# A change to a kernel

A Trainium2 kernel in raw Bass. Each change is traced through the code before it is run; then its result is given, and at the end why.

## The inputs

From the reference program:

~~~python
D_MODEL = 1024
BATCH = 1
SEQ = 256
DEPTH = 2
DEC_BATCH = 1
DEC_SEQ = 256
PAST_LEN = 128
N_EVEN = (DEPTH + 1) // 2
N_ODD = DEPTH // 2
ALPHA = (2.0 * DEPTH) ** 0.25
BETA = (8.0 * DEPTH) ** -0.25
LN_EPS = 1e-5
D_FF = 2816
CONV_W = 4
CONV_PAD_LEFT = 2
ML_WIDTH = D_MODEL
ML_HEADS = 4
ML_DH = ML_WIDTH // ML_HEADS
ML_QKV_BLOCK = 4
ML_NBLK = ML_WIDTH // ML_QKV_BLOCK
ML_CHUNK = 128
LRU_WIDTH = D_MODEL
LRU_BLOCKS = 16
LRU_BDIM = LRU_WIDTH // LRU_BLOCKS
LRU_C = 8.0
HG_HEADS = 8
HG_DH = 128
HG_WIDTH = HG_HEADS * HG_DH
HG_CHUNK = 16
RET_HEADS = 4
RET_DK = 256
RET_DV = 256
RET_QK_WIDTH = RET_HEADS * RET_DK
RET_WIDTH = RET_HEADS * RET_DV
RET_CHUNK = 128
ROPE_BASE = 10000.0
EVEN_SIZES = [ML_WIDTH, ML_WIDTH, LRU_WIDTH, LRU_WIDTH]
ODD_SIZES = [HG_WIDTH] * 5 + [RET_QK_WIDTH, RET_QK_WIDTH, RET_WIDTH, RET_WIDTH]
EVEN_IN = sum(EVEN_SIZES)
ODD_IN = sum(ODD_SIZES)
kernel_name = 'hybrid_bidir_mlstm_rglru_hgrn2_retnet_encoder'
~~~

The reference program's inputs, by name, type and shape:

~~~text
x_prompt: float32 [1, 256, 1024]
x_sample: float32 [1, 256, 1024]
ffn_a_w_in: float32 [2, 1024, 5632]
ffn_a_w_out: float32 [2, 2816, 1024]
ffn_b_w_in: float32 [2, 1024, 5632]
ffn_b_w_out: float32 [2, 2816, 1024]
ln_g: float32 [2, 3, 1024]
ln_b: float32 [2, 3, 1024]
ev_w_in: float32 [1, 1024, 4096]
ev_w_out: float32 [1, 2048, 1024]
ml_conv_w: float32 [1, 4, 1024]
ml_conv_b: float32 [1, 1024]
ml_wq: float32 [1, 256, 4, 4]
ml_wk: float32 [1, 256, 4, 4]
ml_wv: float32 [1, 256, 4, 4]
ml_w_ig: float32 [1, 2, 3072, 4]
ml_b_ig: float32 [1, 2, 4]
ml_w_fg: float32 [1, 2, 3072, 4]
ml_b_fg: float32 [1, 2, 4]
ml_norm_g: float32 [1, 1024]
lru_conv_w: float32 [1, 4, 1024]
lru_conv_b: float32 [1, 1024]
lru_w_a: float32 [1, 2, 16, 64, 64]
lru_b_a: float32 [1, 2, 1024]
lru_w_x: float32 [1, 2, 16, 64, 64]
lru_b_x: float32 [1, 2, 1024]
lru_lambda: float32 [1, 2, 1024]
od_w_in: float32 [1, 1024, 9216]
od_w_out: float32 [1, 2048, 1024]
hg_lb_logits: float32 [2, 1024]
hg_norm_g: float32 [1, 1024]
ret_norm_g: float32 [1, 1024]
~~~

## The kernel

This version passes the check below. Parts that the changes do not touch are left out, as marked.

~~~python
from contextlib import ExitStack
import concourse.bass as bass
import numpy as np
from concourse import mybir
F32 = mybir.dt.float32
F32R = mybir.dt.float32r
U8 = mybir.dt.uint8
ALU = mybir.AluOpType
ACT = mybir.ActivationFunctionType
P = 128
SEQS, L = 2, 256
T = SEQS * L
SB = L // P
NB = SEQS * SB
D = 1024
KD = D // P
FF = 2816
FT = FF // P
KH = FT // 2
DEPTH = 2
ALPHA = (2.0 * DEPTH) ** 0.25
EPS = 1e-5
IN_SLOTS, OUT_SLOTS = 2 * FT, 2 * KD
EV_SLOTS, OD_SLOTS = 4 * KD, 9 * KD
NH = 4
HT = 2
HG = 8
LEVELS = 7
PAD = 3
AHEAD = (1, 3, 5, 6)
VEC = {}
for _name, _n in (("ln_g", 6 * KD), ("ln_b", 6 * KD), ("ml_cw", 4 * KD), ("ml_cb", KD), ("ml_g", KD),
                  ("lru_cw", 4 * KD), ("lru_cb", KD), ("b_a", 2 * KD), ("b_x", 2 * KD), ("lam", 2 * KD),
                  ("lb", 2 * KD), ("hg_g", KD), ("ret_g", KD)):
    VEC[_name] = sum(n for _, n in VEC.values()), _n
NV = sum(n for _, n in VEC.values())
CON = {}
# ... lines 38 to 40 left out
NC = sum(n for _, n in CON.values())
NO = 2 * L + NH * 3 * P
def build(nc, a):
    off = [(nc.sbuf_base + 63) // 64 * 64]
    def at(name, shape, dt, where):
        return nc.alloc_sbuf_tensor_at(name, shape, dt, offset=where)
    def size(shape, dt):
        n = 1
        for s in shape[1:]:
            n *= s
        return (n * (1 if dt == U8 else 4) + 31) // 32 * 32
    def sb(name, shape, dt=F32, area=off):
        t = at("sb_" + name, shape, dt, area[0])
        area[0] += size(shape, dt)
        assert area[0] <= nc.sbuf_usable_end, (name, area[0], nc.sbuf_usable_end)
        return t
    x = sb("x", [P, KD, T])
    xh = sb("xh", [P, KD, T], F32R)
    xl = sb("xl", [P, KD, T], F32R)
# ... lines 60 to 64 left out
    pmask = sb("pmask", [P, LEVELS, P], U8)
    w4 = sb("w4", [P, 3, KD, 4])
    wg = sb("wg", [P, 3 * KD, 4, NH])
    gb = sb("gb", [NH, 4])
    sel = sb("sel", [NH, NH, P])
    sp = sb("sp", [P, 3, 2 * KD])
    hbias = sb("hbias", [P, 4 * KD])
    lb = sb("lb", [P, 3, KD])
    gT = sb("gT", [P, 2, NB, NH])
    odd_area = [off[0]]
    odc = sb("odc", [P, NO], F32, odd_area)
    ev_area = [off[0]]
    negM = sb("negM", [NH, 2, T], F32, ev_area)
    thr = sb("thr", [NH, 2, T], F32, ev_area)
    free = max(odd_area[0], ev_area[0])
    fa = [free]
    hh = sb("hh", [P, FT, T], F32R, fa)
    hl = sb("hl", [P, FT, T], F32R, fa)
    sg = sb("sg", [P, 2, T], F32, fa)
    hf = sb("hf", [P, 2, T], F32, fa)
    sq = at("sb_sq", [P, KD, T], F32, free)
    mask_f = at("sb_mask_f", [P, LEVELS, P], F32, fa[0] - LEVELS * P * 4)
    ma = [free]
    yhA = sb("yhA", [P, KD, T], F32R, ma)
    ylA = sb("ylA", [P, KD, T], F32R, ma)
    yB = ma[0]
    yhB = sb("yhB", [P, KD, T], F32R, ma)
# ... lines 92 to 133 left out
    TA = sb("TA", [P, 3, T], F32, ha)
    TB = sb("TB", [P, 3, T // 2], F32, ha)
    Lo = sb("Lo", [P, 2, T], F32, ha)
    Up = sb("Up", [P, 2, T], F32, ha)
    KQ = sb("KQ", [P, 2, 2, T], F32, hy)
# ... lines 139 to 155 left out
    rrec = sb("rrec", [P, T], F32, ra)
    def cn(name):
        o, n = CON[name]
        return con[:, o:o + n]
    def vc(name, i, n=1):
        return vec[:, bass.ds(VEC[name][0] + i, n)]
    ident, tri = cn("ident"), cn("tri")
    cos, sin = odc[:, 0:L], odc[:, L:2 * L]
    def seqs(ap):
        return ap.rearrange("p (s t) -> p s t", s=SEQS)
    def blocks(ap):
        return ap.rearrange("p (b t) -> p b t", b=NB)
    def halves(ap, B):
        v = ap.rearrange("p r (n two b) -> p r n two b", two=2, b=B)
        return v[:, :, :, 0, :], v[:, :, :, 1, :]
    def spread(ap, B):
        return ap[:, :, :, None].to_broadcast([P, 2, T // (2 * B), B])
    with ExitStack() as ctx:
        ps = ctx.enter_context(nc.psum_tensor("ps", [P, 8, T], F32))
        def sem(name):
            return ctx.enter_context(nc.semaphore("s_" + name))
        const_in, odd_in, x_in, out_done = sem("const_in"), sem("odd_in"), sem("x_in"), sem("out_done")
        raw_in, bd_in = [sem("raw_in0"), sem("raw_in1")], [sem("bd_in0"), sem("bd_in1")]
        hi_done, lo_done, w_used = sem("hi_done"), sem("lo_done"), sem("w_used")
        prep_d, prep_a = sem("prep_d"), sem("prep_a")
        step_done = sem("step_done")
        y_done, mean_mm, cen_done, sq_done = sem("y_done"), sem("mean_mm"), sem("cen_done"), sem("sq_done")
        var_mm, var_in, rstd_done = sem("var_mm"), sem("var_in"), sem("rstd_done")
        x_done, xh_done, xl_done = sem("x_done"), sem("xh_done"), sem("xl_done")
        silu_done, glu_done, h_done = sem("silu_done"), sem("glu_done"), sem("h_done")
        um_zero, u_ev, c_lin, c_done, bd_done = sem("um_zero"), sem("u_ev"), sem("c_lin"), sem("c_done"), sem("bd_done")
        q_mm, k_mm, v_mm, q_ev, k_ev, v_ev = (sem(n) for n in ("q_mm", "k_mm", "v_mm", "q_ev", "k_ev", "v_ev"))
        vt_mm, vt_ev, gates_mm, gtok_ev, rows_mm = (sem(n) for n in ("vt_mm", "vt_ev", "gates_mm", "gtok_ev", "rows_mm"))
        rows_a, g_done, marg_done, thr_done, gT_mm, gT_ev = (
            sem(n) for n in ("rows_a", "g_done", "marg_done", "thr_done", "gT_mm", "gT_ev"))
# ... lines 191 to 212 left out
        stages = []
        for kind in kinds:
            n0 = sum(own[k] + OUT_SLOTS for k, _, _ in stages)
            stages.append((kind, n0, sum(k == "ffn" for k, _, _ in stages)))
        MIX_EVEN, MIX_ODD = NH + KD, HG + NH
        class Slot:
            def __init__(self, n0, i, per, j):
                self.half, self.par = n0 // 2 + (per // 2) * i + j // 2, j % 2
                self.n = 2 * self.half + self.par
        block = ctx.enter_context(nc.Block())
        @block.sync
        def _(sync):
            def load(src, kt, sl):
                sync.wait_ge(hi_done, sl.n + 1)
                sync.wait_ge(lo_done, sl.n + 1)
                sync.dma_start(raw[:, sl.par, 0:kt * P], src).then_inc(raw_in[sl.par], 16)
            def stream(w, first, n, kt, n0):
                with sync.Fori(0, n // 2) as i:
                    for j in range(2):
                        load(slot_of(w, first + 2 * i + j), kt, Slot(n0, i, 2, j))
            def slot_of(w, n):
                return w[bass.ds(n, 1), :, :].rearrange("a p c -> (a p) c")
            sync.dma_start(x[:], a["x_in"].rearrange("k p t -> p k t")).then_inc(x_in, 16)
            for kind, n0, fi in stages:
                if kind == "ffn":
                    stream(a["w_in"], fi * IN_SLOTS, IN_SLOTS, KD, n0)
                    stream(a["w_out"], fi * OUT_SLOTS, OUT_SLOTS, KH, n0 + IN_SLOTS)
                elif kind == "even":
                    stream(a["w_ev"], 0, 2 * KD, KD, n0)
                    with sync.Fori(0, KD // 2) as i:
                        for j in range(2):
                            for h in range(2):
                                load(slot_of(a["w_ev"], 2 * KD + 4 * i + 2 * j + h), KD,
                                     Slot(n0 + 2 * KD, i, 4, 2 * j + h))
                            sync.wait_ge(lzero, 1)
                            sync.wait_ge(lg_mm, 8 * i + 1)
                            for b in range(2):
                                sync.dma_start(
                                    lbd[64 * b:64 * b + 64, j, :, 64 * b:64 * b + 64],
                                    a["w_lru"][bass.ds(4 * i + 2 * j + b, 1), :, :, :].rearrange(
                                        "a c g d -> (a c) g d")).then_inc(bd_in[j], 16)
                    stream(a["w_evo"], 0, OUT_SLOTS, KD, n0 + EV_SLOTS)
                else:
                    sync.wait_ge(mix_done, MIX_EVEN)
                    sync.dma_start(odc[:], a["odc"]).then_inc(odd_in, 16)
                    stream(a["w_od"], 0, OD_SLOTS, KD, n0)
                    stream(a["w_odo"], 0, OUT_SLOTS, KD, n0 + OD_SLOTS)
            sync.wait_ge(x_done, KD * len(stages))
            sync.dma_start(a["out"].rearrange("k p t -> p k t"), x[:]).then_inc(out_done, 16)
            sync.wait_ge(out_done, 16)
        @block.gpsimd
        def _(pool):
            pool.sem_inc(lo_done, 2)
            pool.sem_inc(lix_done, 1)
            for t, name in ((con, "con"), (vec, "vec"), (mask_f, "pmask"), (w4, "w4"), (wg, "wg"), (gb, "gb"), (sel, "sel")):
                pool.dma_start(t[:], a[name]).then_inc(const_in, 16)
            def lo(kt, sl):
                pool.wait_ge(hi_done, sl.n + 3)
                n = kt * P
                pool.tensor_tensor(wl[:, sl.par, 0:n], raw[:, sl.par, 0:n], wh[:, sl.par, 0:n].bitcast(F32),
                                   ALU.subtract).then_inc(lo_done, 1)
            def los(n, kt, n0):
                with pool.Fori(0, n // 2) as i:
                    for j in range(2):
                        lo(kt, Slot(n0, i, 2, j))
            for kind, n0, fi in stages:
                if kind == "ffn":
                    los(IN_SLOTS, KD, n0)
                    los(OUT_SLOTS, KH, n0 + IN_SLOTS)
                elif kind == "even":
                    los(2 * KD, KD, n0)
                    with pool.Fori(0, KD) as t:
                        for j in range(2):
                            lo(KD, Slot(n0 + 2 * KD, t, 2, j))
                        pool.wait_ge(lt_done, 4 * t + 5)
                        pool.wait_ge(mix_done, NH + t)
                        x_ = lx[:].rearrange("p s t -> p (s t)")[:, None, :].to_broadcast([P, 2, T])
                        pool.tensor_tensor(lix[:], th[:, 1, :, :], x_, ALU.mult).then_inc(lix_done, 1)
                        pool.wait_ge(lix_done, 2 * t + 2)
                        pool.tensor_tensor(lix[:], lix[:], x_, ALU.add).then_inc(lix_done, 1)
                    los(OUT_SLOTS, KD, n0 + EV_SLOTS)
                else:
                    los(OD_SLOTS, KD, n0)
                    los(OUT_SLOTS, KD, n0 + OD_SLOTS)
        @block.tensor
        def _(pe):
            pe.sem_inc(w_used, 2)
            for s in (lg_mm, rvt_mm, a_pv, a_diag_mm):
                pe.sem_inc(s, 1)
            def proj(bank, kt, sl, rh, rl, start=True, stop=True):
                pe.wait_ge(hi_done, sl.n + 3)
                pe.wait_ge(lo_done, sl.n + 3)
                out = ps[:, bank, :]
                for k in range(kt):
                    w_h, w_l = (w[:, sl.par, k * P:k * P + P] for w in (wh, wl))
                    pe.matmul(out, w_l, rh(k), start=start and k == 0, stop=False)
                    pe.matmul(out, w_h, rl(k), start=False, stop=False)
                    mm = pe.matmul(out, w_h, rh(k), start=False, stop=stop and k == kt - 1)
                mm.then_inc(w_used, 1)
            def of_x(bank, sl):
                proj(bank, KD, sl, lambda k: xh[:, k, :], lambda k: xl[:, k, :])
            def ffn_in(fi, n0):
                with pe.Fori(0, FT // 2) as i:
                    for b in range(2):
                        pe.wait_ge(glu_done, FT * fi + 2 * i + b + 1)
                        of_x(2 * b, Slot(n0, i, 4, 2 * b))
                        of_x(2 * b + 1, Slot(n0, i, 4, 2 * b + 1))
            def out_phase(ln, n0, kt, parts):
                pe.matmul(ps[:, 6, :], zeros, x0, start=True, stop=False, skip_group_check=True)
                with pe.Fori(0, KD // 2) as i:
                    for b in range(2):
                        pe.wait_ge(y_done, KD * ln + 2 * i + b + 1)
                        for kh, (rh, rl) in enumerate(parts):
                            proj(4 + b, kt, Slot(n0, i, 4, 2 * b + kh), rh, rl, start=kh == 0, stop=kh == 1)
                    for b in range(2):
                        pe.wait_ge(y_done, KD * ln + 2 * i + b + 3)
                        pe.matmul(ps[:, 6, :], cn("mean_d"),
                                  x[:, bass.ds(2 * i + b, 1), :].rearrange("p a t -> p (a t)"),
                                  start=False, stop=False, skip_group_check=True)
                pe.matmul(ps[:, 6, :], zeros, x0, start=False, stop=True, skip_group_check=True).then_inc(mean_mm, 1)
            zeros = cn("zeros")
            x0 = x[:, 0, :]
            def norm_var(ln):
                for k in range(KD):
                    pe.wait_ge(sq_done, KD * ln + k + 1)
                    mm = pe.matmul(ps[:, 7, :], cn("mean_d"), sq[:, k, :], start=k == 0, stop=k == KD - 1)
                mm.then_inc(var_mm, 1)
            def head_mean(c, bank, src, banked):
                pe.wait_ge(hv_done, c + 1)
                banked()
                for z in range(HT):
                    mm = pe.matmul(ps[:, bank, :], cn("mean_256"), src[:, z, :], start=z == 0, stop=z == HT - 1)
                mm.then_inc(hmean_mm, 1)
            def head_var(c, bank, src):
                pe.wait_ge(hsq_done, c + 1)
                for z in range(HT):
                    mm = pe.matmul(ps[:, bank, :], cn("mean_256"), src(z), start=z == 0, stop=z == HT - 1)
                mm.then_inc(hvar_mm, 1)
            def even(n0):
                for t in range(KD + 2):
# ... lines 353 to 374 left out
                    if 1 <= t <= KD:
# ... lines 376 to 378 left out
                        if m >= 1:
                            pe.wait_ge(q_ev, m)
                        pe.matmul(ps[:, 2, :], bd[:, 0, :], cc[:, m % 2, :], start=True, stop=True).then_inc(q_mm, 1)
                        if m >= 1:
                            pe.wait_ge(k_ev, m)
# ... lines 384 to 454 left out
                def lru(i, j):
                    t = 2 * i + j
                    pe.wait_ge(lu_ev, t + 1)
                    of_x(0, Slot(n1, i, 4, 2 * j))
                    pe.wait_ge(gelu_done, t + 1)
                    of_x(1, Slot(n1, i, 4, 2 * j + 1))
                    pe.wait_ge(lx_done, t + 1)
                    pe.wait_ge(bd_in[j], 32 * (i + 1))
                    for g in range(4):
                        pe.wait_ge(lt_done, 4 * t + 1)
                        pe.matmul(ps[:, 2 + g, :], lbd[:, j, g, :], lx[:].rearrange("p s t -> p (s t)"),
                                  start=True, stop=True).then_inc(lg_mm, 1)
# ... lines 467 to 473 left out
                def front(h):
                    pe.wait_ge(a_i, h + 1)
                    for b_ in range(NB):
                        mm = pe.transpose(ps[:, 3, b_ * P:(b_ + 1) * P], hi_[:, b_ * P:(b_ + 1) * P], ident)
                    mm.then_inc(a_vt_mm, 1)
                def diag(h):
                    pe.wait_ge(a_kq, h + 1)
                    pe.wait_ge(a_off, h + 1)
                    for b_ in range(NB):
                        c = slice(b_ * P, (b_ + 1) * P)
                        mm = pe.matmul(ps[:, 5, c], ks[:, c], hq[:, c], start=True, stop=True)
                    mm.then_inc(a_diag_mm, 1)
# ... lines 486 to 488 left out
                    def nxt(k):
                        pe.wait_ge(*read[k])
                        of_x(hgrn_in[k], Slot(n0, i, 10, 5 * b + 5 + k))
# ... lines 492 to 540 left out
                    def slot(m, bank):
                        of_x(bank, Slot(n1, r, 8, m))
# ... lines 543 to 577 left out
                def turn_v(r, z):
                    pe.wait_ge(rv_ev, HT * r + z + 1)
                    pe.wait_ge(rvt_ev, HT * r + z + 1)
                    for b_ in range(NB):
                        mm = pe.transpose(ps[:, 5, b_ * P:(b_ + 1) * P], rv[:, b_ * P:(b_ + 1) * P], ident)
                    mm.then_inc(rvt_mm, 1)
# ... lines 584 to 588 left out
            for st, (kind, n0, fi) in enumerate(stages):
                pe.wait_ge(xl_done, KD * (st + 1))
                if kind == "ffn":
                    ffn_in(fi, n0)
                    pe.wait_ge(h_done, FT * (fi + 1))
                    out_phase(st, n0 + IN_SLOTS, KH, [
                        (lambda k: hh[:, k, :], lambda k: hl[:, k, :]),
                        (lambda k: hh[:, KH + k, :], lambda k: hl[:, KH + k, :])])
                else:
                    (even if kind == "even" else odd)(n0)
                    mixed += MIX_EVEN if kind == "even" else MIX_ODD
                    pe.wait_ge(mix_done, mixed)
                    out_phase(st, n0 + own[kind], KD, [
                        (lambda k: yhA[:, k, :], lambda k: ylA[:, k, :]),
                        (lambda k: yhB[:, k, :], lambda k: ylB[:, k, :])])
                norm_var(st)
        @block.scalar
        def _(act):
            def split(kt, sl):
                act.wait_ge(raw_in[sl.par], 16 * (sl.half + 1))
                act.wait_ge(w_used, sl.n + 1)
                act.activation(wh[:, sl.par, 0:kt * P], raw[:, sl.par, 0:kt * P], ACT.Copy).then_inc(hi_done, 1)
            def used(sl):
                act.wait_ge(w_used, sl.n + 3)
            def ffn(fi, n0, nxt):
                def tile(i, b, after):
                    split(KD, Slot(n0, i, 4, 2 * b + 1))
                    split(after, Slot(n0, i, 4, 2 * b + 2))
                    used(Slot(n0, i, 4, 2 * b))
                    act.wait_ge(glu_done, FT * fi + 2 * i + b + 1)
                    act.activation(sg[:, b, :], ps[:, 2 * b, :], ACT.Silu).then_inc(silu_done, 1)
                with act.Fori(0, FT // 2 - 1) as i:
                    tile(i, 0, KD)
                    tile(i, 1, KD)
                tile(FT // 2 - 1, 0, KD)
                tile(FT // 2 - 1, 1, KH)
                out_splits(n0 + IN_SLOTS, KH, nxt)
            def out_splits(n0, kt, nxt):
                with act.Fori(0, OUT_SLOTS // 2 - 1) as i:
                    split(kt, Slot(n0, i, 2, 1))
                    split(kt, Slot(n0, i, 2, 2))
                split(kt, Slot(n0, OUT_SLOTS // 2 - 1, 2, 1))
                if nxt:
                    split(KD, Slot(n0, OUT_SLOTS // 2 - 1, 2, 2))
            def layer_norm(ln):
                for k in range(KD):
                    act.wait_ge(cen_done, KD * ln + k + 1)
                    act.activation(sq[:, k, :], x[:, k, :], ACT.Square).then_inc(sq_done, 1)
                act.wait_ge(var_in, ln + 1)
                act.activation(sq[:, 1, :], sq[:, 0, :], ACT.Sqrt).then_inc(rstd_done, 1)
                if ln < len(stages) - 1:
                    halves_of_x(ln)
            def halves_of_x(ln):
                for k in range(KD):
                    act.wait_ge(x_done, KD * ln + k + 1)
                    act.activation(xh[:, k, :], x[:, k, :], ACT.Copy).then_inc(xh_done, 1)
            def head_square(c, src, dst):
                act.wait_ge(hcen_done, c + 1)
                act.activation(dst, src[:], ACT.Square).then_inc(hsq_done, 1)
            def head_rstd(c, r):
                act.wait_ge(hvar_in, c + 1)
                act.activation(r, r, ACT.Sqrt).then_inc(hrstd_done, 1)
            def even(n0):
                for t in range(KD + 2):
                    if t < KD:
# ... lines 654 to 657 left out
                        if t >= 2:
                            act.wait_ge(c_lin, t - 1)
                            act.wait_ge(v_mm, t - 1)
                        act.activation(um[:, t % 2, :, 2:2 + L], seqs(ps[:, t % 2, :]), ACT.Copy).then_inc(u_ev, 1)
                    if t >= 2:
                        m = t - 2
                        act.wait_ge(vt_mm, m + 1)
                        act.activation(vT[:, :, m * P:(m + 1) * P], blocks(ps[:, 5, :]), ACT.Copy).then_inc(vt_ev, 1)
                    if 1 <= t <= KD:
                        m = t - 1
                        act.wait_ge(q_mm, m + 1)
                        act.activation(q_all[:, m, :], ps[:, 2, :], ACT.Copy).then_inc(q_ev, 1)
                        act.wait_ge(k_mm, m + 1)
                        act.activation(k_all[:, m, :], ps[:, 3, :], ACT.Copy, scale=1.0 / 16.0).then_inc(k_ev, 1)
                        act.wait_ge(v_mm, m + 1)
                        act.activation(vf[:, m % 2, :], ps[:, 4, :], ACT.Copy).then_inc(v_ev, 1)
                    if t < KD:
                        act.wait_ge(c_lin, t + 1)
                        act.activation(seqs(cc[:, t % 2, :]), cv[:], ACT.Silu, bias=vc("ml_cb", t)).then_inc(c_done, 1)
                act.wait_ge(gates_mm, 1)
                act.activation(gtok[:].rearrange("p b y h -> p (b y h)"), ps[:, 6, 0:NB * 4 * NH],
                               ACT.Copy).then_inc(gtok_ev, 1)
                for d in range(2):
                    act.wait_ge(rows_mm, 2 * d + 2)
# ... lines 682 to 759 left out
                def front(i, b):
                    h = 2 * i + b
                    used(Slot(n0, i, 10, 5 * b))
                    act.wait_ge(a_diag_mm, h + 1)
                    act.activation(hq[:], ps[:, 0, :], ACT.Sigmoid).then_inc(a_sig, 1)
                    for d in range(2):
                        used(Slot(n0, i, 10, 5 * b + 1 + d))
                        act.activation(TA[:, d, :], ps[:, 1 + d, :], ACT.Sigmoid).then_inc(a_sig, 1)
                    used(Slot(n0, i, 10, 5 * b + 4))
                    act.wait_ge(mix_done, MIX_EVEN + h - 1)
                    act.activation(hgs[:, b % 2, :], ps[:, 4, :], ACT.Sigmoid).then_inc(a_sig, 1)
                    act.activation(hi_[:], ps[:, 3, :], ACT.Copy).then_inc(a_i, 1)
                def mix(i, b, more):
                    h = 2 * i + b
                    def ahead(k):
                        split(KD, Slot(n0, i, 10, 5 * b + 5 + k + 1))
# ... lines 776 to 807 left out
                    def sl(m):
                        return Slot(n1, r, 8, m)
# ... lines 810 to 867 left out
        def _(dve):
            steps = [0]
            def step(ins, n=None):
                steps[0] += 1
                ins.then_inc(step_done, 1)
                dve.wait_ge(step_done, steps[0] + loop[0])
            loop = [0]
            class passes:
                def __init__(self, var, n, per):
                    self.var, self.n, self.per = var, n, per
                def __enter__(self):
                    loop[0], self.at = self.per * self.var, steps[0]
                def __exit__(self, *_):
                    assert steps[0] - self.at == self.per, (steps[0] - self.at, self.per)
                    steps[0] += self.per * (self.n - 1)
                    loop[0] = 0
            def ffn(fi, n0):
                n_ = FT // 2
                with dve.Fori(0, n_) as i, passes(i, n_, 2):
                    for b in range(2):
                        j = 2 * i + b
                        dve.wait_ge(silu_done, FT * fi + j + 1)
                        dve.wait_ge(w_used, Slot(n0, i, 4, 2 * b + 1).n + 3)
                        dve.scalar_tensor_tensor(hf[:, b, :], sg[:, b, :], 0.5, ps[:, 2 * b + 1, :], ALU.mult,
                                                 ALU.mult).then_inc(glu_done, 1)
                        dve.wait_ge(glu_done, FT * fi + j + 3)
                        hh_j = hh[:, bass.ds(j, 1), :].rearrange("p a t -> p (a t)")
                        step(dve.tensor_copy(hh_j, hf[:, b, :]))
                        dve.tensor_tensor(hl[:, bass.ds(j, 1), :].rearrange("p a t -> p (a t)"), hf[:, b, :],
                                          hh_j.bitcast(F32), ALU.subtract).then_inc(h_done, 1)
            def residual(ln, n0):
                with dve.Fori(0, KD // 2) as i:
                    for b in range(2):
                        dve.wait_ge(w_used, Slot(n0, i, 4, 2 * b + 1).n + 3)
                        x_k = x[:, bass.ds(2 * i + b, 1), :].rearrange("p a t -> p (a t)")
                        dve.scalar_tensor_tensor(x_k, x_k, ALPHA, ps[:, 4 + b, :], ALU.mult,
                                                 ALU.add).then_inc(y_done, 1)
            def layer_norm(ln):
                dve.wait_ge(mean_mm, ln + 1)
                for k in range(KD):
                    dve.tensor_tensor(x[:, k, :], x[:, k, :], ps[:, 6, :], ALU.subtract).then_inc(cen_done, 1)
                dve.wait_ge(var_mm, ln + 1)
                step(dve.tensor_scalar(sq[:, 0, :], ps[:, 7, :], EPS, None, ALU.add))
                dve.reciprocal(sq[:, 0, :], sq[:, 0, :]).then_inc(var_in, 1)
                dve.wait_ge(rstd_done, ln + 1)
                for k in range(KD):
                    step(dve.tensor_tensor(x[:, k, :], x[:, k, :], sq[:, 1, :], ALU.mult))
                    dve.tensor_scalar(x[:, k, :], x[:, k, :], vc("ln_g", ln * KD + k), vc("ln_b", ln * KD + k),
                                      ALU.mult, ALU.add).then_inc(x_done, 1)
                    if k >= 1 and ln < len(stages) - 1:
                        low_of_x(ln + 1, k - 1)
                if ln < len(stages) - 1:
                    low_of_x(ln + 1, KD - 1)
            def low_of_x(n, k):
                dve.wait_ge(xh_done, KD * n + k + 1)
                dve.tensor_tensor(xl[:, k, :], x[:, k, :], xh[:, k, :].bitcast(F32), ALU.subtract).then_inc(xl_done, 1)
            def head_cen(c, bank, v):
                dve.wait_ge(hmean_mm, c + 1)
                dve.tensor_tensor(v[:], v[:], ps[:, bank, None, :].to_broadcast([P, HT, T]),
                                  ALU.subtract).then_inc(hcen_done, 1)
            def head_norm(c, bank, v, r, g, tile, z_, yh, yl):
                dve.wait_ge(hvar_mm, c + 1)
                step(dve.tensor_scalar(r, ps[:, bank, :], EPS, None, ALU.add))
                dve.reciprocal(r, r).then_inc(hvar_in, 1)
                dve.wait_ge(hrstd_done, c + 1)
                step(dve.tensor_tensor(v[:], v[:], r[:, None, :].to_broadcast([P, HT, T]), ALU.mult))
# ... lines 934 to 939 left out
                dve.tensor_tensor(yl[:, bass.ds(tile, HT), :], v[:], y_h.bitcast(F32),
                                  ALU.subtract).then_inc(mix_done, 1)
            def conv(src, dst, w, b, t):
                for j in range(4):
                    wj = vc(w, KD * j + t)
                    if j:
                        ins = dve.scalar_tensor_tensor(dst[:], src[:, :, j:j + L], wj, dst[:], ALU.mult, ALU.add)
                    elif b:
                        ins = dve.tensor_scalar(dst[:], src[:, :, 0:L], wj, vc(b, t), ALU.mult, ALU.add)
                    else:
                        ins = dve.tensor_scalar(dst[:], src[:, :, 0:L], wj, None, ALU.mult)
                    if j < 3:
                        step(ins)
                return ins
            def even(n0):
                dve.memset(um[:], 0.0).then_inc(um_zero, 1)
                for t in range(KD):
                    if t >= 1:
                        dve.wait_ge(v_mm, t)
                    for j in range(3):
                        ins = dve.tensor_tensor(bd[:, j, :].rearrange("p (b d) -> p b d", d=4),
                                                w4[:, j, t, None, :].to_broadcast([P, 32, 4]),
                                                cn("bd")[:, :, None].to_broadcast([P, 32, 4]), ALU.mult)
                    ins.then_inc(bd_done, 1)
                    dve.wait_ge(u_ev, t + 1)
                    if t >= 1:
# ... lines 966 to 970 left out
                def scan(dst, d0, d1, op0, op1):
                    for q in range(SEQS):
                        for d in range(2):
                            def way(t_):
                                return t_ if d == 0 else t_[:, ::-1]
                            c = slice(q * L, (q + 1) * L)
                            ins = dve.tensor_tensor_scan(way(dst[:, d, c]), way(d0(d, c)), way(d1(d, c)), 0.0, op0, op1)
                    return ins
# ... lines 979 to 1054 left out
            def odd(n0):
# ... lines 1056 to 1078 left out
                    def pred(l):
                        dve.copy_predicated(hat[:, 0, :, :], pmask[:, l, None, :].to_broadcast([P, NB, P]),
                                            blocks(ps[:, 6 - l % 2, :])).then_inc(a_pred, 1)
                        dve.wait_ge(a_pred, LEVELS * h + l + 1)
# ... lines 1083 to 1124 left out
                def rope(r, bank, dst, done, m):
                    dve.wait_ge(w_used, m.n + 3)
                    t1, t2 = seqs(ps[:, bank, :]), seqs(ps[:, bank + 1, :])
                    co, si = (v[:, None, :].to_broadcast([P, SEQS, L]) for v in (cos, sin))
                    for k, (t_, v) in enumerate(((t1, co), (t2, si), (t1, si), (t2, co))):
                        ins = dve.tensor_tensor(seqs(rt[:, k, :]), t_, v, ALU.mult)
                    step(ins)
                    dve.tensor_tensor(dst[:, 0, :], rt[:, 0, :], rt[:, 1, :], ALU.subtract)
                    dve.tensor_tensor(dst[:, 1, :], rt[:, 2, :], rt[:, 3, :], ALU.add).then_inc(done, 1)
                    dve.wait_ge(done, r + 1)
                dve.wait_ge(odd_in, 16)
                def ret(r):
# ... lines 1137 to 1142 left out
                    for st in range(SB):
                        decay = odc[:, bass.ds(2 * L + 3 * P * r + P * (1 - st), L)]
                        ins = dve.tensor_tensor(ratt[:, :, st, :], ps[:, 6:8, st * L:(st + 1) * L],
                                                decay[:, None, :].to_broadcast([P, SEQS, L]), ALU.mult)
                    ins.then_inc(ratt_done, 1)
                    for z in range(HT):
                        dve.wait_ge(rz_ev, HT * r + z + 1)
# ... lines 1150 to 1153 left out
                    ret(r)
            dve.sem_inc(glu_done, 2)
            dve.sem_inc(a_vin, 1)
            dve.sem_inc(y_done, 2)
            dve.wait_ge(const_in, 16 * 7)
            l0, l1 = vc("lb", 0, KD), vc("lb", KD, KD)
            step(dve.tensor_tensor(lb[:, 2, :], l0, l1, ALU.max))
            dve.tensor_copy(pmask[:], mask_f[:])
            dve.tensor_tensor(lb[:, 0, :], l0, lb[:, 2, :], ALU.subtract)
            dve.tensor_tensor(lb[:, 1, :], l1, lb[:, 2, :], ALU.subtract).then_inc(prep_d, 1)
            dve.tensor_scalar(hbias[:], vec[:, bass.ds(VEC["b_a"][0], 4 * KD)], 0.5, None, ALU.mult)
            dve.wait_ge(prep_a, 3)
            step(dve.tensor_scalar(sp[:, 2, :], vc("lam", 0, 2 * KD), -1.0, 0.0, ALU.mult, ALU.max))
            step(dve.tensor_tensor(sp[:, 0, :], sp[:, 2, :], sp[:, 1, :], ALU.add))
            dve.tensor_scalar(sp[:, 1, :], sp[:, 0, :], -4.0, None, ALU.mult)
            dve.tensor_scalar(sp[:, 2, :], sp[:, 0, :], 4.0, None, ALU.mult)
            dve.wait_ge(prep_a, 4)
            step(dve.tensor_tensor(lb[:, 2, :], lb[:, 0, :], lb[:, 1, :], ALU.add))
            step(dve.reciprocal(lb[:, 2, :], lb[:, 2, :]))
            step(dve.tensor_tensor(lb[:, 0, :], lb[:, 1, :], lb[:, 2, :], ALU.mult))
            step(dve.tensor_scalar(lb[:, 1, :], lb[:, 0, :], -1.0, 1.0, ALU.mult, ALU.add))
            for k in range(KD):
                low_of_x(0, k)
            for st, (kind, n0, fi) in enumerate(stages):
                if kind == "ffn":
                    ffn(fi, n0)
                elif kind == "even":
                    even(n0)
                else:
# ... lines 1183 to 1188 left out
    def put(name, v):
        o, n = CON[name]
        con[:, o:o + n] = v
# ... lines 1192 to 1212 left out
        def both(diff):
            fwd = np.where(diff >= 0, np.exp(np.minimum(diff * lg[h], 0.0)), 0.0)
            bwd = np.where(diff <= 0, np.exp(np.minimum(-diff * lg[NH - 1 - h], 0.0)), 0.0)
            return (fwd + bwd) / np.sqrt(HT * P)
# ... lines 1217 to 1220 left out
    def cols(w):
        return np.asarray(w).reshape(-1, P).T
    def slots(w, kh, tiles):
        k, m = w.shape
        w = w.reshape(kh, k // P // kh, P, m // P, P).transpose(3, 0, 2, 1, 4)[tiles]
        return w.reshape(len(tiles) * kh, P, -1)
    v = {k: np.asarray(w) for k, w in v.items()}
    x_in = np.concatenate([v["x_prompt"][0], v["x_sample"][0]], 0).T.reshape(KD, P, T)
# ... lines 1229 to 1252 left out
def kernel(**inputs):
    import concourse.bacc as bacc
    from concourse.bass_utils import run_bass_kernel_spmd
    arrays = _layout(inputs)
    nc = bacc.Bacc("TRN2", target_bir_lowering=False, num_devices=1)
    aps = {k: nc.dram_tensor(k, w.shape, mybir.dt.from_np(w.dtype), kind="ExternalInput").ap()
           for k, w in arrays.items()}
    aps["out"] = nc.dram_tensor("out", (KD, P, T), F32, kind="ExternalOutput").ap()
    build(nc, aps)
    r = run_bass_kernel_spmd(nc, [arrays], core_ids=[0])
    y = r.results[0]["out"].reshape(D, SEQS, L).transpose(1, 2, 0)
    return np.ascontiguousarray(y[0:1]), np.ascontiguousarray(y[1:2])
~~~

## The check

Each version is built for the chip and then run in the instruction-level simulator with its race detector on. The run must end, and the outputs must be finite and agree with the reference within bounds. A version can fail by a data race, a semaphore race, a deadlock, NaN or inf, wrong values, a read of memory that it has not written, or a refusal by the build. The simulator fills memory that was never written with NaN and refuses most reads of bytes that still belong to an earlier tile.

## Change 1, to the kernel above

~~~diff
--- before.py
+++ after.py
@@ -26,6 +26,7 @@
 HT = 2
 HG = 8
 LEVELS = 7
+POOL_SUBS = 3
 PAD = 3
 AHEAD = (1, 3, 5, 6)
 VEC = {}
@@ -68,6 +69,7 @@
     gb = sb("gb", [NH, 4])
     sel = sb("sel", [NH, NH, P])
     sp = sb("sp", [P, 3, 2 * KD])
+    act_one = sb("act_one", [P, 2])
     hbias = sb("hbias", [P, 4 * KD])
     lb = sb("lb", [P, 3, KD])
     gT = sb("gT", [P, 2, NB, NH])
@@ -82,7 +84,7 @@
     hl = sb("hl", [P, FT, T], F32R, fa)
     sg = sb("sg", [P, 2, T], F32, fa)
     hf = sb("hf", [P, 2, T], F32, fa)
-    sq = at("sb_sq", [P, KD, T], F32, free)
+    lt = at("sb_lt", [P, 4, T], F32, fa[0] - 4 * T * 4)
     mask_f = at("sb_mask_f", [P, LEVELS, P], F32, fa[0] - LEVELS * P * 4)
     ma = [free]
     yhA = sb("yhA", [P, KD, T], F32R, ma)
@@ -179,8 +181,9 @@
         hi_done, lo_done, w_used = sem("hi_done"), sem("lo_done"), sem("w_used")
         prep_d, prep_a = sem("prep_d"), sem("prep_a")
         step_done = sem("step_done")
-        y_done, mean_mm, cen_done, sq_done = sem("y_done"), sem("mean_mm"), sem("cen_done"), sem("sq_done")
+        y_done, mean_mm, sum_done, sq_done = sem("y_done"), sem("mean_mm"), sem("sum_done"), sem("sq_done")
         var_mm, var_in, rstd_done = sem("var_mm"), sem("var_in"), sem("rstd_done")
+        msq_done, m_done, sub_done = sem("msq_done"), sem("m_done"), sem("sub_done")
         x_done, xh_done, xl_done = sem("x_done"), sem("xh_done"), sem("xl_done")
         silu_done, glu_done, h_done = sem("silu_done"), sem("glu_done"), sem("h_done")
         um_zero, u_ev, c_lin, c_done, bd_done = sem("um_zero"), sem("u_ev"), sem("c_lin"), sem("c_done"), sem("bd_done")
@@ -271,18 +274,30 @@
                 n = kt * P
                 pool.tensor_tensor(wl[:, sl.par, 0:n], raw[:, sl.par, 0:n], wh[:, sl.par, 0:n].bitcast(F32),
                                    ALU.subtract).then_inc(lo_done, 1)
-            def los(n, kt, n0):
-                with pool.Fori(0, n // 2) as i:
-                    for j in range(2):
+            def los(n, kt, n0, last):
+                with pool.Fori(0, n // 2 - 1) as i:
+                    for j in range(1, 3):
                         lo(kt, Slot(n0, i, 2, j))
-            for kind, n0, fi in stages:
+                lo(kt, Slot(n0, n // 2 - 1, 2, 1))
+                if last:
+                    lo(last, Slot(n0, n // 2 - 1, 2, 2))
+            def low_of_x(n):
+                for k in range(KD):
+                    pool.wait_ge(xh_done, KD * n + k + 1)
+                    pool.tensor_tensor(xl[:, k, :], x[:, k, :], xh[:, k, :].bitcast(F32),
+                                       ALU.subtract).then_inc(xl_done, 1)
+            pool.wait_ge(x_in, 16)
+            low_of_x(0)
+            lo(KD, Slot(0, 0, 2, 0))
+            for st, (kind, n0, fi) in enumerate(stages):
+                more = st < len(stages) - 1
                 if kind == "ffn":
-                    los(IN_SLOTS, KD, n0)
-                    los(OUT_SLOTS, KH, n0 + IN_SLOTS)
+                    los(IN_SLOTS, KD, n0, KH)
+                    los(OUT_SLOTS, KH, n0 + IN_SLOTS, KD if more else 0)
                 elif kind == "even":
-                    los(2 * KD, KD, n0)
+                    los(2 * KD, KD, n0, KD)
                     with pool.Fori(0, KD) as t:
-                        for j in range(2):
+                        for j in range(1, 3):
                             lo(KD, Slot(n0 + 2 * KD, t, 2, j))
                         pool.wait_ge(lt_done, 4 * t + 5)
                         pool.wait_ge(mix_done, NH + t)
@@ -290,10 +305,16 @@
                         pool.tensor_tensor(lix[:], th[:, 1, :, :], x_, ALU.mult).then_inc(lix_done, 1)
                         pool.wait_ge(lix_done, 2 * t + 2)
                         pool.tensor_tensor(lix[:], lix[:], x_, ALU.add).then_inc(lix_done, 1)
-                    los(OUT_SLOTS, KD, n0 + EV_SLOTS)
+                    los(OUT_SLOTS, KD, n0 + EV_SLOTS, KD if more else 0)
                 else:
-                    los(OD_SLOTS, KD, n0)
-                    los(OUT_SLOTS, KD, n0 + OD_SLOTS)
+                    los(OD_SLOTS, KD, n0, KD)
+                    los(OUT_SLOTS, KD, n0 + OD_SLOTS, KD if more else 0)
+                pool.wait_ge(m_done, st + 1)
+                pool.wait_ge(sq_done, (KD - 1) * (st + 1))
+                for k in range(KD - POOL_SUBS, KD):
+                    pool.tensor_tensor(x[:, k, :], x[:, k, :], lt[:, 0, :], ALU.subtract).then_inc(sub_done, 1)
+                if more:
+                    low_of_x(st + 1)
         @block.tensor
         def _(pe):
             pe.sem_inc(w_used, 2)
@@ -318,25 +339,22 @@
                         of_x(2 * b, Slot(n0, i, 4, 2 * b))
                         of_x(2 * b + 1, Slot(n0, i, 4, 2 * b + 1))
             def out_phase(ln, n0, kt, parts):
-                pe.matmul(ps[:, 6, :], zeros, x0, start=True, stop=False, skip_group_check=True)
-                with pe.Fori(0, KD // 2) as i:
+                def tiles(i):
                     for b in range(2):
                         pe.wait_ge(y_done, KD * ln + 2 * i + b + 1)
                         for kh, (rh, rl) in enumerate(parts):
                             proj(4 + b, kt, Slot(n0, i, 4, 2 * b + kh), rh, rl, start=kh == 0, stop=kh == 1)
-                    for b in range(2):
-                        pe.wait_ge(y_done, KD * ln + 2 * i + b + 3)
-                        pe.matmul(ps[:, 6, :], cn("mean_d"),
-                                  x[:, bass.ds(2 * i + b, 1), :].rearrange("p a t -> p (a t)"),
-                                  start=False, stop=False, skip_group_check=True)
-                pe.matmul(ps[:, 6, :], zeros, x0, start=False, stop=True, skip_group_check=True).then_inc(mean_mm, 1)
-            zeros = cn("zeros")
-            x0 = x[:, 0, :]
-            def norm_var(ln):
-                for k in range(KD):
-                    pe.wait_ge(sq_done, KD * ln + k + 1)
-                    mm = pe.matmul(ps[:, 7, :], cn("mean_d"), sq[:, k, :], start=k == 0, stop=k == KD - 1)
-                mm.then_inc(var_mm, 1)
+                tiles(0)
+                for k in range(2):
+                    pe.wait_ge(y_done, KD * ln + k + 3)
+                    mm = pe.matmul(ps[:, 6, :], cn("mean_256"), x[:, k, :], start=k == 0, stop=k == 1)
+                mm.then_inc(mean_mm, 1)
+                with pe.Fori(1, KD // 2) as i:
+                    tiles(i)
+                pe.wait_ge(sum_done, (KD - 1) * (ln + 1))
+                pe.matmul(ps[:, 6, :], cn("mean_d"), lt[:, 0, :], start=True, stop=True).then_inc(mean_mm, 1)
+                pe.wait_ge(sq_done, (KD - 1) * (ln + 1))
+                pe.matmul(ps[:, 7, :], cn("mean_d"), lt[:, 1, :], start=True, stop=True).then_inc(var_mm, 1)
             def head_mean(c, bank, src, banked):
                 pe.wait_ge(hv_done, c + 1)
                 banked()
@@ -601,7 +619,6 @@
                     out_phase(st, n0 + own[kind], KD, [
                         (lambda k: yhA[:, k, :], lambda k: ylA[:, k, :]),
                         (lambda k: yhB[:, k, :], lambda k: ylB[:, k, :])])
-                norm_var(st)
         @block.scalar
         def _(act):
             def split(kt, sl):
@@ -631,11 +648,16 @@
                 if nxt:
                     split(KD, Slot(n0, OUT_SLOTS // 2 - 1, 2, 2))
             def layer_norm(ln):
-                for k in range(KD):
-                    act.wait_ge(cen_done, KD * ln + k + 1)
-                    act.activation(sq[:, k, :], x[:, k, :], ACT.Square).then_inc(sq_done, 1)
+                act.activation(act_one[:, 1:2], act_one[:, 0:1], ACT.Ln)
+                act.wait_ge(mean_mm, 2 * ln + 2)
+                act.activation(lt[:, 0, :], ps[:, 6, :], ACT.Copy).then_inc(m_done, 1)
+                act.wait_ge(sq_done, (KD - 1) * (ln + 1))
+                act.wait_ge(m_done, ln + 1)
+                act.activation(lt[:, 2, :], lt[:, 0, :], ACT.Square).then_inc(msq_done, 1)
                 act.wait_ge(var_in, ln + 1)
-                act.activation(sq[:, 1, :], sq[:, 0, :], ACT.Sqrt).then_inc(rstd_done, 1)
+                act.activation(lt[:, 1, :], lt[:, 3, :], ACT.Ln).then_inc(rstd_done, 1)
+                act.wait_ge(rstd_done, 2 * ln + 1)
+                act.activation(lt[:, 3, :], lt[:, 1, :], ACT.Exp, scale=-0.5).then_inc(rstd_done, 1)
                 if ln < len(stages) - 1:
                     halves_of_x(ln)
             def halves_of_x(ln):
@@ -896,31 +918,52 @@
                         dve.tensor_tensor(hl[:, bass.ds(j, 1), :].rearrange("p a t -> p (a t)"), hf[:, b, :],
                                           hh_j.bitcast(F32), ALU.subtract).then_inc(h_done, 1)
             def residual(ln, n0):
-                with dve.Fori(0, KD // 2) as i:
+                S, Q, sq = (lt[:, k, :] for k in range(3))
+                c = ps[:, 6, :]
+                for k in range(2):
+                    dve.wait_ge(w_used, Slot(n0, 0, 4, 2 * k + 1).n + 3)
+                    dve.scalar_tensor_tensor(x[:, k, :], x[:, k, :], ALPHA, ps[:, 4 + k, :], ALU.mult,
+                                             ALU.add).then_inc(y_done, 1)
+                dve.wait_ge(mean_mm, 2 * ln + 1)
+                dve.tensor_tensor(x[:, 0, :], x[:, 0, :], c, ALU.subtract)
+                step(dve.tensor_tensor(x[:, 1, :], x[:, 1, :], c, ALU.subtract))
+                dve.tensor_tensor(S, x[:, 0, :], x[:, 1, :], ALU.add).then_inc(sum_done, 1)
+                dve.tensor_tensor(sq, x[:, 0, :], x[:, 0, :], ALU.mult)
+                step(dve.tensor_tensor(Q, x[:, 1, :], x[:, 1, :], ALU.mult))
+                dve.tensor_tensor(Q, Q, sq, ALU.add).then_inc(sq_done, 1)
+                n_ = KD // 2 - 1
+                with dve.Fori(0, n_) as i, passes(i, n_, 4):
                     for b in range(2):
-                        dve.wait_ge(w_used, Slot(n0, i, 4, 2 * b + 1).n + 3)
-                        x_k = x[:, bass.ds(2 * i + b, 1), :].rearrange("p a t -> p (a t)")
-                        dve.scalar_tensor_tensor(x_k, x_k, ALPHA, ps[:, 4 + b, :], ALU.mult,
-                                                 ALU.add).then_inc(y_done, 1)
+                        k = 2 * i + b + 2
+                        x_k = x[:, bass.ds(k, 1), :].rearrange("p a t -> p (a t)")
+                        step(dve.scalar_tensor_tensor(x_k, x_k, ALPHA, c, ALU.mult, ALU.subtract))
+                        dve.wait_ge(w_used, Slot(n0, i, 4, 2 * b + 5).n + 3)
+                        dve.tensor_tensor(x_k, x_k, ps[:, 4 + b, :], ALU.add).then_inc(y_done, 1)
+                        dve.wait_ge(y_done, KD * ln + k + 3)
+                        dve.wait_ge(sum_done, (KD - 1) * ln + k - 1)
+                        dve.tensor_tensor(S, S, x_k, ALU.add).then_inc(sum_done, 1)
+                        dve.wait_ge(sq_done, (KD - 1) * ln + k - 1)
+                        step(dve.tensor_tensor(sq, x_k, x_k, ALU.mult))
+                        dve.tensor_tensor(Q, Q, sq, ALU.add).then_inc(sq_done, 1)
             def layer_norm(ln):
-                dve.wait_ge(mean_mm, ln + 1)
+                def sub(k):
+                    return dve.tensor_tensor(x[:, k, :], x[:, k, :], lt[:, 0, :], ALU.subtract)
+                dve.wait_ge(m_done, ln + 1)
+                sub(0)
+                dve.wait_ge(msq_done, ln + 1)
+                dve.wait_ge(var_mm, ln + 1)
+                dve.scalar_tensor_tensor(lt[:, 3, :], ps[:, 7, :], EPS, lt[:, 2, :], ALU.add,
+                                         ALU.subtract).then_inc(var_in, 1)
+                for k in range(1, KD - POOL_SUBS):
+                    ins = sub(k)
+                step(ins)
+                dve.wait_ge(rstd_done, 2 * ln + 2)
                 for k in range(KD):
-                    dve.tensor_tensor(x[:, k, :], x[:, k, :], ps[:, 6, :], ALU.subtract).then_inc(cen_done, 1)
-                dve.wait_ge(var_mm, ln + 1)
-                step(dve.tensor_scalar(sq[:, 0, :], ps[:, 7, :], EPS, None, ALU.add))
-                dve.reciprocal(sq[:, 0, :], sq[:, 0, :]).then_inc(var_in, 1)
-                dve.wait_ge(rstd_done, ln + 1)
-                for k in range(KD):
-                    step(dve.tensor_tensor(x[:, k, :], x[:, k, :], sq[:, 1, :], ALU.mult))
+                    if k >= KD - POOL_SUBS:
+                        dve.wait_ge(sub_done, POOL_SUBS * ln + k - (KD - POOL_SUBS) + 1)
+                    step(dve.tensor_tensor(x[:, k, :], x[:, k, :], lt[:, 3, :], ALU.mult))
                     dve.tensor_scalar(x[:, k, :], x[:, k, :], vc("ln_g", ln * KD + k), vc("ln_b", ln * KD + k),
                                       ALU.mult, ALU.add).then_inc(x_done, 1)
-                    if k >= 1 and ln < len(stages) - 1:
-                        low_of_x(ln + 1, k - 1)
-                if ln < len(stages) - 1:
-                    low_of_x(ln + 1, KD - 1)
-            def low_of_x(n, k):
-                dve.wait_ge(xh_done, KD * n + k + 1)
-                dve.tensor_tensor(xl[:, k, :], x[:, k, :], xh[:, k, :].bitcast(F32), ALU.subtract).then_inc(xl_done, 1)
             def head_cen(c, bank, v):
                 dve.wait_ge(hmean_mm, c + 1)
                 dve.tensor_tensor(v[:], v[:], ps[:, bank, None, :].to_broadcast([P, HT, T]),
@@ -1157,6 +1200,7 @@
             dve.sem_inc(y_done, 2)
             dve.wait_ge(const_in, 16 * 7)
             l0, l1 = vc("lb", 0, KD), vc("lb", KD, KD)
+            dve.memset(act_one[:], 1.0)
             step(dve.tensor_tensor(lb[:, 2, :], l0, l1, ALU.max))
             dve.tensor_copy(pmask[:], mask_f[:])
             dve.tensor_tensor(lb[:, 0, :], l0, lb[:, 2, :], ALU.subtract)
@@ -1172,8 +1216,6 @@
             step(dve.reciprocal(lb[:, 2, :], lb[:, 2, :]))
             step(dve.tensor_tensor(lb[:, 0, :], lb[:, 1, :], lb[:, 2, :], ALU.mult))
             step(dve.tensor_scalar(lb[:, 1, :], lb[:, 0, :], -1.0, 1.0, ALU.mult, ALU.add))
-            for k in range(KD):
-                low_of_x(0, k)
             for st, (kind, n0, fi) in enumerate(stages):
                 if kind == "ffn":
                     ffn(fi, n0)
~~~

### Trace

1. The diff, hunk by hunk.
 - `POOL_SUBS = 3`; `act_one`, a [P, 2] SBUF tensor; `lt`, [P, 4, T], replaces `sq` and sits at `fa[0] - 4 * T * 4`.
 - Semaphores: `cen_done` becomes `sum_done`; `msq_done`, `m_done` and `sub_done` are new.
 - GpSimd: `los` runs shifted by one slot; `low_of_x` moves here from VectorE; three mean subtractions per norm are added.
 - TensorE: an early mean of x tiles 0 and 1 goes to bank 6, then the mean of S to bank 6 and of Q to bank 7; `norm_var` goes.
 - ScalarE: rstd by Ln and Exp over `lt`.
 - VectorE: `residual` accumulates S and Q; `layer_norm` is rewritten; `act_one` is set; the opening `low_of_x` goes.

2. Placement of `lt`. It takes 4·512·4 = 8192 bytes, ending at `fa[0]`. `sg` and `hf` take 4096 bytes each and come last in `fa`, so lt[0], lt[1] are `sg` and lt[2], lt[3] are `hf`. From `free`, `hh` and `hl` take 90112 bytes, so lt starts at free+90112. `mask_f` (3584 bytes) also ends there, but VectorE reads it once at startup, before any norm. Does lt strike live yh/yl tiles in a mix stage? Each takes 16384 bytes. `yhA`, `ylA` and `yhB` follow from `free`; `ylB`'s line is left out. Four in a row would end at free+65536. The mix temporaries are left out; TensorE waits for `mix_done` at its full count before the output phase, and VectorE's first lt write follows `w_used` of that phase.

3. Are `sg` and `hf` dead when VectorE writes S, Q and sq? TensorE waits `h_done, FT * (fi + 1)` before `out_phase`, and VectorE waits for an output slot's `w_used`. Every `sg` and `hf` reader is therefore finished.

4. Opening of `residual`, ln=0. `y_done` starts at 2. Tile 0 and tile 1 raise it to 4; TensorE waits 3, then 4, and multiplies x[0], x[1] by `mean_256`, with `mean_mm` going to 1. VectorE waits 1 and subtracts c from tiles 0 and 1. The matmul has finished reading x and writing bank 6. `step` on the second subtraction precedes S; one more `step` precedes Q += sq. `sum_done` and `sq_done` reach 1.

5. The loop, n_=3. First trip, b=0: k=2, x_2 = ALPHA·x_2 − c; then a wait on Slot(n0,0,4,5), n = n0+5, which is the second slot of TensorE's i=1, b=0. Correct. The add reads bank 4 and `y_done` reaches 5; the wait is k+3 = 5. `sum_done` is awaited at 1, giving 2; likewise `sq_done`. Middle trip i=1, b=1: k=5, slot n0+4+7 = n0+11, right for tile 5. Last: k=7, slot n0+15, waits at 6, ending at 7 = KD−1. There are two steps per b, four per trip, equal to `passes(i, n_, 4)`. The waits on the previous `sq_done` also guard rewriting sq.

6. Could anyone still read x[k] when it is scaled before its slot wait? xh and xl were built earlier; TensorE waited `xl_done` before the stage, and the new means read only tiles 0 and 1. Nobody remains.

7. TensorE banks. Tile i, b waits `y_done` 2i+b+1: i=1, b=0 needs 3, so bank 4 has been emptied of tile 0. Bank 6 is overwritten only after `sum_done` 7, and c's last read by VectorE comes before that. Bank 7 waits `sq_done` 7. Its previous reader, VectorE's `var_in` instruction, belongs to the previous norm, already ordered. The two groups in bank 6 are sequential and each starts with `start=True`.

8. Norm on ScalarE, ln=0. `mean_mm` 2 precedes the copy of bank 6 into lt[0], so TensorE has read S. `sq_done` 7 frees lt[2] before the square. VectorE waits `msq_done` and `var_mm`, then writes lt[3] = (mean of Q + EPS) − mean². One input is in PSUM, which the Trainium skill allows. Ln overwrites Q in lt[1] only after `var_in`, hence after `var_mm`. `rstd_done` 1 orders Exp behind Ln; VectorE waits 2. For ln=1 the values are 3 and 4. The values agree: removing c from every feature leaves the normalised result unchanged, and exp(−0.5·ln v) is 1/sqrt(v).

9. Who writes `act_one` first? VectorE's memset precedes its prep steps; ScalarE reaches `layer_norm` only after waits on counts that stage work on VectorE raises later. The column is written before it is read.

10. GpSimd subtracts tiles 5, 6, 7 after `m_done` and `sq_done` 7; VectorE takes 0 to 4. The scaling loop waits `sub_done` 1, 2, 3 at k=5, 6, 7, and 4, 5, 6 next norm. The `step(ins)` for tile 4 covers 0 to 4. All operands are in SBUF, legal for GpSimd. Tile 0 is subtracted before `msq_done`, but only lt[0] is shared and only read.

11. `low_of_x` on GpSimd. For stage 0 it waits `x_in`, then `xh_done` k+1; later, KD·(st+1)+k+1, and ScalarE's half waits `x_done`. xl's old readers finished before `m_done`. Does the lost VectorE increment of `xl_done` remove TensorE's order behind the constant DMAs? TensorE's printed ffn path reads `con` only in `out_phase`, after `y_done` and `h_done` from VectorE, which had waited `const_in`. If a mix stage comes first its opening lines are partly unseen. `lt` itself is free for the next stage since xl_done follows all of it.

12. Shifted `los`. Slot 0 first, then trip i=0 gives slots 1, 2; the tail gives n−1 and the next phase's slot 0, with KH for the FFN output. ScalarE splits that slot before `layer_norm` (`if nxt`), so GpSimd reaches `m_done`. wl reuse is covered by `split`'s `w_used` wait.

13. Even LRU loop: trip t now does slots 2t+1 and 2t+2 before lix of tile t. Can ScalarE be holding split 2t+2 until lix? Its lru lines are left out. TensorE uses slot 2t at the start of `lru`, and printed FFN splits run one slot ahead. At t=7 the slot is n0+32, the first output slot. No printed line makes a cycle; this cannot be settled further.

14. Space grows by 32 bytes. Weighed together, every traced count matches. The riskiest new access is the three x tiles subtracted by GpSimd, closed by `dve.wait_ge(sub_done, POOL_SUBS * ln + k - (KD - POOL_SUBS) + 1)`. The remaining doubt is the unseen LRU split order, a possible deadlock. The forecast is a pass.

Verdict before the run: it passes the check (chance of passing: 80 in 100).

### Result

The version passed the check.

## Why change 1 passed

A near version failed with a data race:

~~~text
PsumBankConflict: PSUM bank conflict (core 0): Activation READ(ps) and the earlier DVE READ(ps) both use PSUM bank 6, partitions 0-31, and nothing orders them: the earlier instruction is DVE instruction #119 and engine Activation is only synchronized with DVE instructions through #116.
Prior Instruction I-7854 : DVE TensorTensor wait:S[s_mean_mm]>=2 out=[dt.float32@sb_x_49_set:[[4096, 128], [1, 512]]] in=[dt.float32@sb_x_49_set:[[4096, 128], [1, 512]], dt.float32@ps_set+3072:[[4096, 128], [1, 512]]] op=AluOpType.subtract 
[cut]
~~~

From that version to this one:

~~~diff
--- before.py
+++ after.py
@@ -311,4 +311,5 @@
                     los(OUT_SLOTS, KD, n0 + OD_SLOTS, KD if more else 0)
                 pool.wait_ge(m_done, st + 1)
+                pool.wait_ge(sq_done, (KD - 1) * (st + 1))
                 for k in range(KD - POOL_SUBS, KD):
                     pool.tensor_tensor(x[:, k, :], x[:, k, :], lt[:, 0, :], ALU.subtract).then_inc(sub_done, 1)
@@ -650,6 +651,8 @@
                 act.activation(act_one[:, 1:2], act_one[:, 0:1], ACT.Ln)
                 act.wait_ge(mean_mm, 2 * ln + 2)
-                act.activation(lt[:, 2, :], ps[:, 6, :], ACT.Square).then_inc(msq_done, 1)
                 act.activation(lt[:, 0, :], ps[:, 6, :], ACT.Copy).then_inc(m_done, 1)
+                act.wait_ge(sq_done, (KD - 1) * (ln + 1))
+                act.wait_ge(m_done, ln + 1)
+                act.activation(lt[:, 2, :], lt[:, 0, :], ACT.Square).then_inc(msq_done, 1)
                 act.wait_ge(var_in, ln + 1)
                 act.activation(lt[:, 1, :], lt[:, 3, :], ACT.Ln).then_inc(rstd_done, 1)
@@ -945,6 +948,6 @@
             def layer_norm(ln):
                 def sub(k):
-                    return dve.tensor_tensor(x[:, k, :], x[:, k, :], ps[:, 6, :], ALU.subtract)
-                dve.wait_ge(mean_mm, 2 * ln + 2)
+                    return dve.tensor_tensor(x[:, k, :], x[:, k, :], lt[:, 0, :], ALU.subtract)
+                dve.wait_ge(m_done, ln + 1)
                 sub(0)
                 dve.wait_ge(msq_done, ln + 1)
~~~

The easiest place to break is bank 6 at the start of the norm, where both ScalarE and VectorE need the mean. In the passing version only ScalarE reads it there: `act.activation(lt[:, 0, :], ps[:, 6, :], ACT.Copy).then_inc(m_done, 1)`. VectorE's `sub` takes `lt[:, 0, :]` after `dve.wait_ge(m_done, ln + 1)`, and the square also reads `lt[:, 0, :]`.

ScalarE's copy is behind VectorE's earlier reads of `c`. The last one is stepped before `sum_done` 7, on which TensorE waits before raising `mean_mm` to 2.

The near version shows what this prevents. Its `sub(0)` read `ps[:, 6, :]` behind `mean_mm` alone, as did ScalarE's square and copy. The message names DVE #119, a subtract waiting `s_mean_mm>=2`: `sub(0)`. ScalarE was ordered only through #116, likely the last `sum_done` addition, since two instructions for sq and Q follow it. The Activation side is cut, likely the square.

The deciding rule is in the message and agrees with the Trainium skill's page on PSUM: two engines on one bank and quadrant collide, reads against reads included.

The added `sq_done` waits guard other bytes: `lt[:, 2, :]` and x tile 7, which VectorE may still be reading after `sum_done` 7. The near version lacked both, but its message does not name those bytes, and no run that lacks only these waits is shown.

On a chip. No chip run of this version is shown, and a pass in the simulator leaves that open.

The trace in hindsight. One sentence of step 7 is false as a general claim: the previous reader of bank 7 is not always the `var_in` instruction of the previous norm, since in the odd stage VectorE's `ratt` instructions read `ps[:, 6:8, st * L:(st + 1) * L]`. The order still holds there, because VectorE raises `sq_done` later in its own program. The trace reached the pass without naming the risk that the near version hit. Step 7 ordered TensorE's overwrite of bank 6 behind VectorE's reads of `c`, and step 8 placed ScalarE's copy after `mean_mm` 2, but neither asked whether VectorE could read bank 6 beside that copy. Steps 8 and 10 do hold the `sq_done` guards on lt[2] and on the GpSimd tiles. The choice in step 14 of the GpSimd subtraction as riskiest was a judgement; its `sub_done` line does not bear on bank 6. Steps 2, 11 and 13 rested partly on left-out lines. The result settles for the simulator the doubts about mix temporaries under lt, the constants' ordering and the LRU split order.

To carry over. When a change lets a second engine use a PSUM result, check that the two engines' reads of that bank and quadrant are ordered with each other, not only with the matmul. Here one engine copies the bank to SBUF and the other reads the copy.
